# A change to a kernel

A Trainium2 kernel in Tile. Each change is traced through the code before it is run; then its result is given, and at the end why.

## The inputs

From the reference program:

~~~python
D_MODEL = 1024
BATCH = 1
SEQ = 512
DEPTH = 2
GRID_W = 64
CTX_LEN = 256
N_BRANCH = 4
BRANCH_W = 512
RW_HEADS = 8
RW_HEAD = 64
RW_C = RW_HEADS * RW_HEAD
RW_DECAY_LORA = 64
RW_ICLR_LORA = 64
RW_GN_EPS = 64e-5
RW_SHIFT_W = 3 * RW_C + RW_DECAY_LORA + RW_ICLR_LORA
CONV_CH = 512
CONV_K = 31
CONV_LN_EPS = 1e-5
WA_HEADS = 8
WA_KV_HEADS = 2
WA_HEAD = 64
WA_GROUP = WA_HEADS // WA_KV_HEADS
WINDOW = 128
BLOCK = 128
WA_SCALE = WA_HEAD ** -0.5
MLA_HEADS = 8
MLA_Q_RANK = 256
MLA_KV_RANK = 128
MLA_NOPE = 64
MLA_ROPE = 32
MLA_V = 64
MLA_SCALE = (MLA_NOPE + MLA_ROPE) ** -0.5
ROPE_BASE = 10000.0
NORM_EPS = 1e-6
IN_SPLITS = (
    ("rw", RW_SHIFT_W),
    ("cv_glu", 2 * CONV_CH),
    ("wa_q", WA_HEADS * WA_HEAD),
    ("wa_k", WA_KV_HEADS * WA_HEAD),
    ("wa_v", WA_KV_HEADS * WA_HEAD),
    ("mla_dq", MLA_Q_RANK),
    ("mla_dkv", MLA_KV_RANK),
    ("mla_kr", MLA_ROPE),
    ("z", N_BRANCH * BRANCH_W),
    ("gate", N_BRANCH * D_MODEL),
)
~~~

The reference program's inputs, by name, type and shape:

~~~text
x: float32 [1, 512, 1024]
c: float32 [1, 1024]
ctx: float32 [1, 256, 1024]
c_ctx: float32 [1024]
norm_w: float32 [2, 1024]
ada_w: float32 [2, 1024, 3072]
ada_b: float32 [2, 3072]
w_in: float32 [2, 1024, 10016]
rwkv_mu: float32 [2, 1664]
rwkv_w0: float32 [2, 2, 512]
rwkv_w_up: float32 [2, 2, 64, 512]
rwkv_a0: float32 [2, 2, 512]
rwkv_a_up: float32 [2, 2, 64, 512]
rwkv_k_k: float32 [2, 512]
rwkv_k_a: float32 [2, 512]
rwkv_r_k: float32 [2, 8, 64]
rwkv_gn_w: float32 [2, 512]
rwkv_gn_b: float32 [2, 512]
conv_w: float32 [2, 31, 512]
conv_b: float32 [2, 512]
conv_ln_w: float32 [2, 512]
conv_ln_b: float32 [2, 512]
attn_sink: float32 [2, 8]
mla_q_norm: float32 [2, 256]
mla_q_up: float32 [2, 256, 768]
mla_kv_norm: float32 [2, 128]
mla_kv_up: float32 [2, 128, 1024]
w_branch: float32 [2, 4, 512, 1024]
w_out: float32 [2, 1024, 1024]
final_norm_w: float32 [1024]
~~~

## The kernel

This version passes the check below. Parts that the changes do not touch are left out, as marked.

~~~python
import math
from contextlib import ExitStack
import numpy as np
import concourse.bass as bass
import concourse.tile as tile
from concourse import mybir
F32 = mybir.dt.float32
F32R = mybir.dt.float32r
BF16 = mybir.dt.bfloat16
AF = mybir.ActivationFunctionType
ALU = mybir.AluOpType
AX = mybir.AxisListType
PSUM = bass.MemoryType.PSUM
DRAM = bass.MemoryType.DRAM
D = 1024
KT = 8
TC, TX = 256, 512
TT_ = TC + TX
NL = 2
SEG_C, SEG_X = (0, TC), (TC, TT_)
C0 = math.exp(-0.5)
NCH = TT_ // 64
NCC = TC // 64
GT, GC, NG = 256, 4, 3
TILES = {}
def _tile_columns():
    cols = []
    def add(name, lst):
        TILES[name] = len(cols)
        cols.append(list(lst) + [-1] * (128 - len(lst)))
# ... lines 31 to 62 left out
def branch_rows(b, i):
    if b == 2:
        return list(range(64 * i, 64 * i + 64)) + list(range(64 * (4 + i), 64 * (4 + i) + 64))
    return list(range(128 * i, 128 * i + 128))
COLS = _tile_columns()
NT = len(COLS)
PAR = {}
def _par_layout():
    off = 0
    for name, n in (("nw", 8), ("adab", 24), ("mu", 13), ("w0", 8), ("a0", 8), ("kk", 4), ("ka", 4),
                    ("rk", 4), ("gnw", 4), ("gnb", 4), ("cb", 4), ("clw", 4), ("clb", 4), ("qn", 2),
                    ("kvn", 1), ("sink", 8), ("cw", 124), ("fnw", 8)):
        PAR[name] = (off, n)
        off += n
    return off
NPAR = _par_layout()
CST = {}
def _constants():
# ... lines 81 to 83 left out
    def add(name, a):
        nonlocal off
        CST[name] = (off, a.shape[1])
        parts.append(a.astype(f))
        off += a.shape[1]
# ... lines 89 to 92 left out
    add("mask", np.tile(np.concatenate([strict, incl], 1), (2, 1)))
    add("blk", np.kron(np.eye(2), np.ones((64, 64))))
    add("ones", np.ones((128, 128)))
    add("eye2", np.tile(np.eye(64), (2, 1)))
    add("scan", np.tile((np.arange(GT) % 64 != 0).astype(f)[None], (128, 1)))
    add("sel", (np.arange(128)[:, None] % 32 == np.arange(2)[None, :]).astype(f))
    return np.concatenate(parts, 1)
CONST = _constants()
NCONST = CONST.shape[1]
def _rope_tables():
# ... lines 103 to 105 left out
    def tab(q4):
        freqs = (np.float32(10000.0) ** (-np.arange(q4, dtype=f) / f(q4))).astype(f)
        cos, sin = np.zeros((4 * q4, TX), f), np.zeros((4 * q4, TX), f)
        for h in range(2):
            ang = pos[h][None, :] * freqs[:, None]
            for m in range(2):
                rows = slice(2 * q4 * h + q4 * m, 2 * q4 * h + q4 * (m + 1))
                cos[rows] = np.cos(ang)
                sin[rows] = np.sin(ang) * (-1 if m == 0 else 1)
        return cos, sin
# ... lines 116 to 125 left out
    return np.concatenate([np.tile(c, (2, 1)), np.tile(s, (2, 1)), m, rot, lo, hi], 1).astype(f)
ROPE = _rope_tables()
def pack(inp):
    f = np.float32
    A = {k: np.asarray(v) for k, v in inp.items()}
# ... lines 131 to 151 left out
    def put(name, a):
        o, n = PAR[name]
        par[:, :, o:o + n] = a.reshape(NL, n, 128).transpose(0, 2, 1)
# ... lines 155 to 169 left out
class Net:
    def __init__(self, es, tc, a, out, taps=None):
        self.es, self.tc, self.nc, self.a, self.out = es, tc, tc.nc, a, out
        self.taps = taps or {}
        self.uid = 0
        nc = self.nc
        self.cp = es.enter_context(tc.tile_pool(name="const", bufs=1))
        self.hp = es.enter_context(tc.tile_pool(name="hx", bufs=KT))
        self.wp = es.enter_context(tc.tile_pool(name="w", bufs=2))
        self.ps = es.enter_context(tc.tile_pool(name="ps", bufs=1, space=PSUM))
        self.dr = es.enter_context(tc.tile_pool(name="dr", bufs=1, space=DRAM))
        self.cst = self.cp.tile([128, NCONST], F32, name="cst")
        nc.sync.dma_start(self.cst, a["cst"])
    def n(self, s):
        self.uid += 1
        return f"{s}_{self.uid}"
    def c(self, name):
        o, n = CST[name]
        return self.cst[:, o:o + n]
    def pm(self, name, i=0, n=1):
        o, _ = PAR[name]
        return self.par[:, o + i:o + i + n]
    def pd(self, n=512):
        return self.ps.tile([128, n], F32, tag="d", name=self.n("d"), bufs=2)
    def psum(self, tag, shape, bufs):
        return self.pp.tile(shape, F32, tag=tag, name=self.n(tag), bufs=bufs)
    def pA(self, shape):
        return self.psum("A", shape, 3)
    def pB(self, shape):
        return self.psum("B", shape, 2)
    def pE(self, shape):
        return self.psum("E", shape, 1)
    def pS(self):
        return self.psum("S", [128, 1024], 2)
    def pT(self, shape):
        return self.psum("T", shape, 1)
    def tap(self, name, ap):
        if name in self.taps:
            self.nc.sync.dma_start(self.taps[name], ap)
    def split_w(self, src, n=1024):
        nc, tc = self.nc, self.tc
        out = []
        for o in range(0, n, 512):
            raw = self.wp.tile([128, 512], F32, tag="raw", name=self.n("raw"), bufs=3)
            hi = self.wp.tile([128, 512], F32R, tag="wh", name=self.n("wh"), bufs=3)
            lo = self.wp.tile([128, 512], F32R, tag="wl", name=self.n("wl"), bufs=3)
            with tc.high_priority(1000000):
                nc.sync.dma_start(raw, src[:, o:o + 512])
                nc.scalar.copy(hi, raw)
                nc.gpsimd.tensor_tensor(out=lo, in0=raw, in1=hi.bitcast(F32), op=ALU.subtract)
            out.append((hi, lo))
        return out
    def mm3(self, ps, wh, wl, xh, xl, first, last):
        mm = self.nc.tensor.matmul
        mm(ps, lhsT=wh, rhs=xh, start=first, stop=False)
        mm(ps, lhsT=wh, rhs=xl, start=False, stop=False)
        mm(ps, lhsT=wl, rhs=xh, start=False, stop=last)
    def dense(self, w, xs, segs):
        outs = []
        nk = len(xs)
        for s0, s1 in segs:
            ps = self.pd(s1 - s0)
            outs.append(ps)
            for h, (wh, wl) in enumerate(w):
                for i in range(4):
                    k, c = 4 * h + i, slice(128 * i, 128 * i + 128)
                    self.mm3(ps, wh[:, c], wl[:, c], xs[k][0][:, s0:s1], xs[k][1][:, s0:s1], k == 0, k == nk - 1)
        return outs
    def proj(self, l, name, segs):
        return self.dense(self.split_w(self.a["w_in"][l, TILES[name]]), self.hx, segs)
    def silu_c(self, xp):
        nc, cp = self.nc, self.cp
        cT = xp.tile([128, 16], F32, name="cT")
        nc.sync.dma_start(cT, self.a["cT"])
        th = xp.tile([128, 16], F32, name="cth")
        nc.scalar.activation(th, cT, AF.Tanh, scale=0.5)
        nc.vector.tensor_scalar(out=th, in0=th, scalar1=0.5, scalar2=0.5, op0=ALU.mult, op1=ALU.add)
        self.sc = cp.tile([128, KT, 32], F32, name="silc")
        nc.vector.memset(self.sc, 0.0)
        nc.vector.tensor_tensor(out=self.sc[:, :, 0:2], in0=cT.rearrange("p (k j) -> p k j", j=2),
                                in1=th.rearrange("p (k j) -> p k j", j=2), op=ALU.mult)
    def ada(self, pool, bufs, psum, l, fts, mod, par):
        nc = self.nc
        for ft in fts:
            bank = psum([128, 130])
            ps, pm = bank[:, :128], bank[:, 128:]
            for h in range(2):
                raw = pool.tile([128, 512], F32, tag="araw", name=self.n("ada"), bufs=bufs)
# ... lines 258 to 261 left out
            s = pool.tile([128, 128], F32, tag="adas", name=self.n("adas"), bufs=min(bufs, 2))
# ... lines 263 to 267 left out
    def ada_later(self, n=1):
        for _ in range(min(n, len(self.later))):
            self.ada(self.gp, 1, self.pT, *self.later.pop(0))
    def layer_params(self, l):
        nc, cp = self.nc, self.cp
        par = cp.tile([128, NPAR], F32, tag="par", name=f"par{l}", bufs=2)
        nc.sync.dma_start(par, self.a["par"][l])
        mod = cp.tile([128, 24, 2], F32, tag="mod", name=f"mod{l}", bufs=2)
        return par, mod
    def derived(self):
        nc = self.nc
        d = self.cp.tile([128, 64], F32, tag="dpar", name=self.n("dpar"), bufs=1)
        self.dp = {}
        off = 0
        for name, src, m, b in (("mu1", "mu", -1.0, 1.0), ("muh", "mu", 0.5, 0.0), ("w0h", "w0", 0.5, 0.0),
                                ("a0h", "a0", 0.5, 0.0), ("ka1", "ka", -0.5, 1.0), ("kah", "ka", 0.5, 0.0)):
            n = PAR[src][1]
            nc.vector.tensor_scalar(out=d[:, off:off + n], in0=self.pm(src, 0, n), scalar1=m, scalar2=b,
                                    op0=ALU.mult, op1=ALU.add)
            self.dp[name] = d[:, off:off + n]
            off += n
    def rstd(self, pool, sqs, scale, eps, segs, nm):
        nc = self.nc
        out = pool.tile([128, TT_], F32, tag="rstd", name=self.n(nm), bufs=1)
        for s0, s1 in segs:
            ps = self.pB([128, s1 - s0])
            for i, sq in enumerate(sqs):
                nc.tensor.matmul(ps, lhsT=self.c("ones"), rhs=sq[:, s0:s1], start=i == 0, stop=i == len(sqs) - 1)
            nc.vector.tensor_scalar(out=out[:, s0:s1], in0=ps, scalar1=scale, scalar2=eps, op0=ALU.mult, op1=ALU.add)
            nc.scalar.activation(out[:, s0:s1], out[:, s0:s1], AF.Sqrt)
            nc.vector.reciprocal(out[:, s0:s1], out[:, s0:s1])
        return out
    def norm_mod(self, l, xt):
        nc, tc = self.nc, self.tc
        with tc.tile_pool(name=f"nm{l}", bufs=2, reuse_waits="tile") as pool:
            A = self.cp.tile([128, KT, 2], F32, tag="modA", name=self.n("modA"), bufs=1)
            sqs = []
            for k in range(KT):
                sq = pool.tile([128, TT_], F32, tag="sq", name=self.n("sq"), bufs=2)
# ... lines 307 to 310 left out
            for k in range(KT):
                nc.vector.scalar_tensor_tensor(out=A[:, k], in0=self.mod[:, 8 + k, :], scalar=1.0,
                                               in1=self.pm("nw", k, 1).to_broadcast([128, 2]), op0=ALU.add, op1=ALU.mult)
                hi = self.hp.tile([128, TT_], F32R, tag="hxh", name=self.n("hxh"))
                lo = self.hp.tile([128, TT_], F32R, tag="hxl", name=self.n("hxl"))
                t = pool.tile([128, TT_], F32, tag="hxt", name=self.n("hxt"), bufs=3)
# ... lines 317 to 324 left out
    def shift_mix(self, rp, pss, segs, m, o):
        nc = self.nc
        for ps, (s0, s1) in zip(pss, segs):
            n = s1 - s0
            f = rp.tile([128, TX + 2], F32, tag="f", name=self.n("f"), bufs=1)
            nc.gpsimd.memset(f[:, 0:n + 2:n + 1], 0.0)
            nc.scalar.copy(f[:, 1:1 + n], ps)
            nc.gpsimd.tensor_tensor(out=o[:, s0:s1], in0=f[:, 0:n], in1=f[:, 2:2 + n], op=ALU.add)
            nc.scalar.activation(f[:, 1:1 + n], f[:, 1:1 + n], AF.Identity, scale=self.dp["mu1"][:, m:m + 1])
            nc.vector.scalar_tensor_tensor(out=o[:, s0:s1], in0=o[:, s0:s1], scalar=self.dp["muh"][:, m:m + 1],
                                           in1=f[:, 1:1 + n], op0=ALU.mult, op1=ALU.add)
    def rwkv(self, l, rp):
        nc = self.nc
        self.last = l == NL - 1
        both = (SEG_C, SEG_X)
        wa = rp.tile([128, TT_], F32, tag="wa", name=self.n("wa"), bufs=1)
# ... lines 341 to 344 left out
        def fill(n):
            for _ in range(min(n, len(units))):
                units.pop(0)()
        self.rwkv_proj(l, rp, 0)
        st = self.rwkv_state(l, rp, 0)
# ... lines 350 to 376 left out
    def rwkv_proj(self, l, rp, p):
        nc = self.nc
        both = (SEG_C, SEG_X)
        for i, nm in ((1, "k"), (2, "v"), (0, "r")):
            segs = (SEG_X,) if self.last and nm == "r" else both
            t = rp.tile([128, TT_], F32, tag="stg", name=self.n("stg"), bufs=1)
            self.shift_mix(rp, self.proj(l, f"{nm}{p}", segs), segs, 4 * i + p, t)
            d = self.dr.tile([128, TT_], F32, tag=f"{nm}mix", name=self.n(f"{nm}mix"), bufs=4)
            self.rkv[nm, p] = d
            nc.sync.dma_start(d[:, segs[0][0]:TT_], t[:, segs[0][0]:TT_])
    def rwkv_state(self, l, rp, p):
        nc = self.nc
        st = {"p": p, "KB": {}, "KR": {}, "v2": {}, "M": None, "o": {}, "c": None}
        st["wup"] = rp.tile([128, 2, 128], F32, tag="wup", name=self.n("wup"), bufs=1)
        nc.sync.dma_start(st["wup"], self.a["w_up"][l].rearrange("p (d c) -> p d c", d=2)[:, :, 128 * p:128 * p + 128])
        st["Dl"] = rp.tile([128, 2, NCH], F32, tag="Dl", name=self.n("Dl"), bufs=2)
        st["bon"] = self.dr.tile([128, TT_], F32, tag="bon", name=self.n("bon"), bufs=2)
        return st
    def rwkv_prep(self, rp, g, wa, st):
        nc = self.nc
        p = st["p"]
        s0, s1 = GT * g, GT * g + GT
        n = GT
        readout = not (self.last and g == 0)
        for x in ((0,) if g == 0 else (1, 2) if g == 1 else ()):
            st["KB"][x] = rp.tile([128, 2, GC, 2, 64], F32, tag="KB", name=self.n("KB"), bufs=4)
            st["KR"][x] = rp.tile([128, GC, 2, 2, 64], F32, tag="KR", name=self.n("KR"), bufs=4)
            st["v2"][x] = rp.tile([128, GC, 2, 64], F32, tag="v2", name=self.n("v2"), bufs=4)
        dest = (g, (0, 2, 1)[g])
        ch = lambda ap: ap.rearrange("p (c t) -> p c t", t=64)
        T = lambda nm, tag="tmp", bufs=4: rp.tile([128, GT], F32, tag=tag, name=self.n(nm), bufs=bufs)
        V, S, P = nc.vector, nc.scalar, nc.gpsimd
        col = lambda nm, i: self.pm(nm, i)
        dcol = lambda nm, i: self.dp[nm][:, i:i + 1]
        Dl = st["Dl"]
# ... lines 412 to 416 left out
        P.tensor_copy(st["v2"][dest[0]][:, :, 1, :], ch(v))
        S.copy(st["v2"][dest[1]][:, :, 0, :], ch(v)[:, ::-1, ::-1])
        sq = T("sq")
        S.activation(sq, k, AF.Square, scale=col("kk", p))
        ps = self.pE([128, n])
        nc.tensor.matmul(ps, lhsT=self.c("blk"), rhs=sq, start=True, stop=True)
        inv = T("inv")
        V.tensor_scalar(out=inv, in0=ps, scalar1=1e-24, scalar2=None, op0=ALU.max)
# ... lines 425 to 427 left out
        V.scalar_tensor_tensor(out=kk, in0=k, scalar=col("kk", p), in1=inv, op0=ALU.mult, op1=ALU.mult)
        kx, ky = T("kx"), T("ky")
        V.tensor_scalar(out=kx, in0=k, scalar1=dcol("kah", p), scalar2=None, op0=ALU.mult)
        V.tensor_scalar(out=ky, in0=k, scalar1=dcol("ka1", p), scalar2=None, op0=ALU.mult)
        kds = []
        for d in range(2):
# ... lines 434 to 452 left out
            L = T("L")
            V.tensor_tensor_scan(out=L, data0=self.c("scan"), data1=lw, initial=0.0, op0=ALU.mult, op1=ALU.add)
            E = rp.tile([128, GC, 65], F32, tag="E", name=self.n("E"), bufs=1)
# ... lines 456 to 475 left out
    def rwkv_gram(self, rp, st):
# ... lines 477 to 479 left out
        for c in range(0, NCH, 2):
            x, cl = c // GC, c % GC
            KB, KR = st["KB"][x], st["KR"][x]
            w = 64 if (self.last and x == 0) else 128
            G = rp.tile([128, 2, 2, 2, 128], F32, tag="G", name=self.n("G"), bufs=NCH // 2 + 1)
# ... lines 485 to 498 left out
    def rwkv_inverse(self, rp, st):
        nc = self.nc
        V, S, P = nc.vector, nc.scalar, nc.gpsimd
        Gs = st["G"]
        nb = 2 * NCH
        T = lambda nm, tag: rp.tile([128, 32, 32], F32, tag=tag, name=self.n(nm), bufs=1)
        AT, B, X = T("AT", "AT"), T("B", "B"), T("X", "X")
        P.memset(AT[:, :, nb:32], 0.0)
        for x, G in enumerate(Gs):
# ... lines 508 to 513 left out
        V.transpose(out=flat(B), in_=flat(AT))
        P.memset(X, 0.0)
        P.memset(flat(X)[:, ::33], 1.0)
        tmp = rp.tile([128, 256], F32, tag="Xt", name=self.n("Xt"), bufs=1)
# ... lines 518 to 523 left out
        U, TA = T("U", "AT"), T("TA", "B")
        V.transpose(out=TA.rearrange("p q s -> p s q"), in_=X)
        V.transpose(out=U.rearrange("p q t -> p t q"), in_=X.rearrange("p s t -> p t s"))
        Y = T("Y", "X")
        TM = rp.tile([128, nb, 64], F32, tag="TM", name=self.n("TM"), bufs=1)
# ... lines 529 to 535 left out
        for q0, q1 in ((0, 16), (16, 24)):
            ps = self.pA([128, q1 - q0, 32])
            for q in range(q0, q1):
                for d in range(2):
                    a, b = slice(64 * d, 64 * d + 32), slice(64 * d + 32, 64 * d + 64)
                    nc.tensor.matmul(ps[b, q - q0, :], lhsT=Gq[q // 4][a, q % 4, d, 32:64], rhs=TA[a, q, :],
                                     start=True, stop=True)
            for d in range(2):
                b = slice(64 * d + 32, 64 * d + 64)
                S.copy(Y[b, q0:q1, :], ps[b])
            ps = self.pA([128, q1 - q0, 32])
            for q in range(q0, q1):
                for d in range(2):
                    a, b = slice(64 * d, 64 * d + 32), slice(64 * d + 32, 64 * d + 64)
                    nc.tensor.matmul(ps[a, q - q0, :], lhsT=Y[b, q, :], rhs=TM[b, q, 32:64], start=True, stop=True)
            for d in range(2):
                a = slice(64 * d, 64 * d + 32)
                S.mul(TM[a, q0:q1, 32:64], ps[a], -1.0)
    def rwkv_chunk(self, rp, st, c):
        cur = st["c"] or self.chunk_front(rp, st, c)
        st["c"] = self.chunk_front(rp, st, c + 2) if c + 2 < NCH else None
        self.chunk_back(rp, st, c, *cur)
    def chunk_front(self, rp, st, c):
        nc = self.nc
        V, S, mm = nc.vector, nc.scalar, nc.tensor.matmul
        half = (slice(0, 64), slice(64, 128))
        ident = self.c("ident")
        g, cl = c // GC, c % GC
        KB, KR, v2, G, TM = st["KB"][g], st["KR"][g], st["v2"][g], st["G"][c // 2], st["TM"]
        T = lambda nm, shape, bufs=2: rp.tile(shape, F32, tag=nm, name=self.n(nm), bufs=bufs)
        psa = self.pA([128, 2, 2, 128])
        psb = self.pA([128, 2, 2, 128])
        for i in range(2):
            for d in range(2):
                nc.tensor.transpose(psa[:, i, d], KB[:, d, cl + i].rearrange("p a b -> p (a b)"), ident)
        for i in range(2):
            nc.tensor.transpose(psb[:, 0, i], KR[:, cl + i, 0].rearrange("p a b -> p (a b)"), ident)
            nc.tensor.transpose(psb[:, 1, i], v2[:, cl + i].rearrange("p a b -> p (a b)"), ident)
        KBt = T("KBt", [128, 2, 2, 2, 64])
        X = T("Xc", [128, 2, 2, 128], 1)
        VU = T("VU", [128, 2, 2, 2, 64])
        S.copy(KBt.rearrange("p i d j n -> p (i d j n)"), psa.rearrange("p i d n -> p (i d n)"))
        S.copy(X[:, :, :, 0:64], psb[:, 0].rearrange("p i (j n) -> p i j n", j=2))
        for d in range(2):
            h = half[1 - d]
            V.tensor_copy(VU[h, d], psb[h, 1].rearrange("p i (j v) -> p i j v", j=2))
        ps = self.pA([128, 2, 2, 64])
        for i in range(2):
            for j in range(2):
                for d in range(2):
                    h = half[1 - d]
                    mm(ps[half[d], i, j], lhsT=G[h, j, i, d, 0:64], rhs=VU[h, d, i, j], start=True, stop=True)
        S.mul(X[:, :, :, 64:128], ps, -1.0)
        ps = self.pA([128, 2, 2, 128])
        for i in range(2):
            for j in range(2):
                for d in range(2):
                    h = half[d]
                    mm(ps[h, i, j], lhsT=TM[h, 2 * c + 2 * j + i, :], rhs=X[h, i, j, :], start=True, stop=True)
        W = T("W", [128, 2, 2, 64], 1)
        V.tensor_copy(W, ps[:, :, :, 0:64])
        for d in range(2):
            h = half[d]
            S.copy(VU[h, d], ps[h, :, :, 64:128])
        return KBt, VU, W
    def chunk_back(self, rp, st, c, KBt, VU, W):
        nc, tc = self.nc, self.tc
        V, S, mm = nc.vector, nc.scalar, nc.tensor.matmul
        half = (slice(0, 64), slice(64, 128))
        g, cl = c // GC, c % GC
        KR, G, Dl = st["KR"][g], st["G"][c // 2], st["Dl"]
        T = lambda nm, shape, bufs=2: rp.tile(shape, F32, tag=nm, name=self.n(nm), bufs=bufs)
        read = not (self.last and g == 0)
        PT = T("PT", [128, 2, 2, 64])
        RT = T("RT", [128, 2, 2, 64])
        pps = [self.pB([128, 2, 2, 64]) for d in range(2)]
        for x in range(2 if read else 1):
            for i in range(2):
                for j in range(2):
                    for d in range(2):
                        h = half[d]
                        mm(pps[d][half[j], x, i], lhsT=W[h, i, j],
                           rhs=G[h, j, i, d, 64:128] if x else KBt[h, i, d, j], start=True, stop=True)
        for d, pp in enumerate(pps):
            V.tensor_tensor(out=PT[:, d], in0=self.c("eye2").unsqueeze(1).to_broadcast([128, 2, 64]), in1=pp[:, 0],
                            op=ALU.subtract)
            if read:
                V.tensor_tensor(out=RT[:, d], in0=KR[:, cl:cl + 2, 1, d, :], in1=pp[:, 1], op=ALU.subtract)
        ps = self.pB([128, 2, 2, 64])
        for i in range(2):
            for d in range(2):
                for j in range(2):
                    mm(ps[half[j], d, i], lhsT=KBt[:, i, d, j], rhs=VU[:, d, i, j], start=True, stop=True)
        Q = T("Q", [128, 2, 2, 64])
        V.tensor_tensor(out=Q, in0=ps, in1=Dl[:, :, c:c + 2].unsqueeze(3).to_broadcast([128, 2, 2, 64]), op=ALU.mult)
        Ms = []
        for i in range(2):
            M = st["M"]
            Ms.append(M)
            if c + i == NCH - 1:
                break
            if M is None:
                st["M"] = Q[:, :, 0]
                continue
            pm = self.pB([128, 2, 64])
            for d in range(2):
                for j in range(2):
                    mm(pm[half[j], d], lhsT=PT[half[j], d, i], rhs=M[half[j], d], start=True, stop=True)
            M2 = T("M", [128, 2, 64], 2)
            for d in range(2):
                V.scalar_tensor_tensor(out=M2[:, d], in0=pm[:, d], scalar=Dl[:, d, c + i:c + i + 1], in1=Q[:, d, i],
                                       op0=ALU.mult, op1=ALU.add)
            st["M"] = M2
        if not read:
            return
        po = self.pB([128, 2, 2, 64])
        with tc.manual_schedule(engines={mybir.EngineType.PE}):
            for i in range(2):
                m0 = Ms[i]
                for d in range(2):
                    for j in range(2):
                        mm(po[half[j], d, i], lhsT=VU[:, d, i, j], rhs=G[:, j, i, d, 64:128],
                           start=True, stop=m0 is None)
                    if m0 is not None:
                        for j in range(2):
                            mm(po[half[j], d, i], lhsT=m0[half[j], d], rhs=RT[half[j], d, i], start=False, stop=True)
        sg, e0, e1 = (0, 0, NCC) if g == 0 else (1, NCC, NCH)
        if c == e0:
            st["o"][sg] = rp.tile([128, 64 * (e1 - e0)], F32, tag=f"o{sg}", name=self.n("o"), bufs=1)
        o = st["o"][sg]
        for d in range(2):
# ... lines 667 to 669 left out
            if c < (e0 + e1) // 2:
                S.copy(dst, po[:, d])
            else:
                V.tensor_tensor(out=dst, in0=dst, in1=po[:, d], op=ALU.add)
    def rwkv_post(self, rp, p, st):
        nc = self.nc
        V, S = nc.vector, nc.scalar
        for g in range(1 if self.last else 0, NG):
# ... lines 678 to 681 left out
            ps = self.pB([128, n])
            nc.tensor.matmul(ps, lhsT=self.c("blk"), rhs=x, start=True, stop=True)
            V.scalar_tensor_tensor(out=x, in0=ps, scalar=-1.0 / 64, in1=x, op0=ALU.mult, op1=ALU.add)
            sq = rp.tile([128, n], F32, tag="gsq", name=self.n("gsq"), bufs=1)
            S.activation(sq, x, AF.Square)
            ps = self.pB([128, n])
            nc.tensor.matmul(ps, lhsT=self.c("blk"), rhs=sq, start=True, stop=True)
            V.tensor_scalar(out=sq, in0=ps, scalar1=1.0 / 64, scalar2=64e-5, op0=ALU.mult, op1=ALU.add)
            S.activation(sq, sq, AF.Sqrt)
            V.reciprocal(sq, sq)
            V.tensor_tensor(out=x, in0=x, in1=sq, op=ALU.mult)
            S.activation(x, x, AF.Identity, bias=self.pm("gnb", p), scale=self.pm("gnw", p))
            bv = rp.tile([128, n], F32, tag="gsq", name=self.n("bl"), bufs=1)
            nc.sync.dma_start(bv, st["bon"][:, s0:s1])
            V.tensor_tensor(out=x, in0=x, in1=bv, op=ALU.add)
            nc.sync.dma_start(self.y[0][:, p, s0:s1], x)
    def side_units(self, l, rp):
        nc = self.nc
        V, S = nc.vector, nc.scalar
        both = (SEG_C, SEG_X)
        full = both if l < NL - 1 else (SEG_X,)
        self.sp, self.cv = {}, {}
        def store(name, t, segs):
            self.sp[name] = self.dr.tile([128, TT_], F32, tag="sp" + name, name=self.n("sp" + name), bufs=1)
            s0, s1 = segs[0][0], segs[-1][1]
            nc.sync.dma_start(self.sp[name][:, s0:s1], t[:, s0:s1])
        def plain(name, segs):
            t = rp.tile([128, TT_], F32, tag="stg", name=self.n("stg"), bufs=1)
            for ps, (s0, s1) in zip(self.proj(l, name, segs), segs):
                S.copy(t[:, s0:s1], ps)
            store(name, t, segs)
        def glu(i):
            t = rp.tile([128, TT_], F32, tag="stg", name=self.n("stg"), bufs=1)
            for ps, (s0, s1) in zip(self.proj(l, f"gb{i}", full), full):
                S.activation(t[:, s0:s1], ps, AF.Tanh, scale=0.5)
            for ps, (s0, s1) in zip(self.proj(l, f"ga{i}", full), full):
                V.scalar_tensor_tensor(out=t[:, s0:s1], in0=t[:, s0:s1], scalar=1.0, in1=ps,
                                       op0=ALU.add, op1=ALU.mult)
            store(f"u{i}", t, full)
            self.conv_taps(l, rp, i)
        def gate(b, i):
            t = rp.tile([128, TT_], F32, tag="stg", name=self.n("stg"), bufs=1)
            for ps, (s0, s1) in zip(self.proj(l, f"z{b}{i}", full), full):
                S.activation(t[:, s0:s1], ps, AF.Tanh, scale=0.5)
                V.scalar_tensor_tensor(out=t[:, s0:s1], in0=t[:, s0:s1], scalar=1.0, in1=ps,
                                       op0=ALU.add, op1=ALU.mult)
            store(f"z{b}{i}", t, full)
# ... lines 729 to 733 left out
    def conv_taps(self, l, rp, i):
        nc, tc = self.nc, self.tc
        V, S = nc.vector, nc.scalar
        with tc.high_priority(-1000000):
            self.cv[i] = self.dr.tile([128, TT_], F32, tag=f"cv{i}", name=self.n("cv"), bufs=1)
            for s0, s1 in (SEG_C, SEG_X) if l < NL - 1 else (SEG_X,):
                n = s1 - s0
                u = rp.tile([128, TX + 30], F32, tag="cu", name=self.n("cu"), bufs=1)
# ... lines 742 to 744 left out
                acc = rp.tile([128, TX], F32, tag="cacc", name=self.n("cacc"), bufs=1)[:, :n]
# ... lines 746 to 752 left out
    def conv_norm(self, l, cp):
        nc = self.nc
        V, S = nc.vector, nc.scalar
        segs = (SEG_X, SEG_C) if l < NL - 1 else (SEG_X,)
        ln = self.cp.tile([128, 8], F32, tag="lnh", name=self.n("lnh"), bufs=1)
        o = PAR["clw"][0]
        V.tensor_scalar(out=ln, in0=self.par[:, o:o + 8], scalar1=0.5, scalar2=None, op0=ALU.mult)
        y = self.y[1]
        for s0, s1 in segs:
            n = s1 - s0
            xs = []
            for i in range(4):
                x = cp.tile([128, TX], F32, tag="cx", name=self.n("cx"), bufs=4)[:, :n]
# ... lines 766 to 772 left out
            for i in range(4):
                V.scalar_tensor_tensor(out=xs[i], in0=ps, scalar=-1.0 / 512, in1=xs[i], op0=ALU.mult, op1=ALU.add)
                sq = cp.tile([128, TX], F32, tag="ctmp", name=self.n("csq"), bufs=1)[:, :n]
                S.activation(sq, xs[i], AF.Square)
                nc.tensor.matmul(pv, lhsT=self.c("ones"), rhs=sq, start=i == 0, stop=i == 3)
            r = cp.tile([128, TX], F32, tag="crs", name=self.n("crs"), bufs=1)[:, :n]
# ... lines 779 to 781 left out
            for i in range(4):
# ... lines 783 to 785 left out
                th = cp.tile([128, TX], F32, tag="ctmp", name=self.n("cth"), bufs=1)[:, :n]
# ... lines 787 to 789 left out
    def softmax(self, ap, rows, scale, sink=None):
        nc = self.nc
        V, S = nc.vector, nc.scalar
        n = len(rows)
        st = ap.tile([128, 6, 4], F32, tag="st", name=self.n("st"), bufs=3)
        m, nm, tot, e = st[:, 0], st[:, 1], st[:, 2], st[:, 3]
        for i, (scores, P) in enumerate(rows):
# ... lines 797 to 809 left out
        for i, (_, P) in enumerate(rows):
            V.tensor_scalar(out=P, in0=P, scalar1=st[:, 4, i:i + 1], scalar2=None, op0=ALU.mult)
    def pt_copy(self, out, in_):
        self.alt = getattr(self, "alt", 0) + 1
        if self.alt % 2:
            self.nc.scalar.copy(out, in_)
        else:
            self.nc.vector.tensor_copy(out, in_)
    def window(self, l, ap):
        nc = self.nc
        V, S, P_ = nc.vector, nc.scalar, nc.gpsimd
        both = (SEG_C, SEG_X)
        full = both if l < NL - 1 else (SEG_X,)
        ident = self.c("ident")
        rt = ap.tile([128, 2 * TX + 384], F32, tag="rope", name=self.n("rope"), bufs=1)
# ... lines 825 to 827 left out
        mk = ap.tile([128, 3, 128], BF16, tag="wmask", name=self.n("wmask"), bufs=1)
        V.tensor_copy(mk[:, 0:2], rt[:, 2 * TX + 128:].rearrange("p (a b) -> p a b", a=2))
        V.tensor_copy(mk[:, 2], ident)
        sk8 = self.cp.tile([128, 8], F32, tag="sk8", name=self.n("sk8"), bufs=1)
        V.tensor_scalar(out=sk8, in0=self.pm("sink", 0, 8), scalar1=8.0, scalar2=None, op0=ALU.mult)
        def rope(x):
            ps = self.pS()[:, :TX]
            nc.tensor.matmul(ps, lhsT=rot, rhs=x, start=True, stop=True)
            t = ap.tile([128, TX], F32, tag="rtmp", name=self.n("rtmp"), bufs=1)
            V.tensor_tensor(out=t, in0=ps, in1=sin, op=ALU.mult)
            V.tensor_tensor(out=x, in0=x, in1=cos, op=ALU.mult)
            P_.tensor_tensor(out=x, in0=x, in1=t, op=ALU.add)
        k = ap.tile([128, TT_], F32, tag="ak", name=self.n("ak"), bufs=1)
        nc.sync.dma_start(k, self.sp["ak"])
        rope(k[:, TC:])
        v = ap.tile([128, TT_], F32, tag="av", name=self.n("av"), bufs=1)
        nc.sync.dma_start(v, self.sp["av"])
        vt = ap.tile([128, 6, 128], F32, tag="avt", name=self.n("avt"), bufs=1)
# ... lines 846 to 866 left out
        def readout(Ps, kblocks, kv, acc, dst):
            rows = slice(64 * kv, 64 * kv + 64)
            for x, kb in enumerate(kblocks):
# ... lines 870 to 872 left out
                PT = ap.tile([128, 512], F32, tag="aPT", name=self.n("aPT"), bufs=2)
# ... lines 874 to 876 left out
            if kv:
                st = ap.tile([128, 4, 128], F32, tag="aO", name=self.n("aO"), bufs=1)
                S.copy(st, acc)
                nc.sync.dma_start(dst, st)
        for seg in full[::-1]:
# ... lines 882 to 884 left out
            for i in range(4):
                q = ap.tile([128, TX], F32, tag="aq", name=self.n("aq"), bufs=4)[:, :s1 - s0]
# ... lines 887 to 891 left out
            for b in range(nb):
# ... lines 893 to 895 left out
                for kv in range(2):
                    rows = slice(64 * kv, 64 * kv + 64)
                    Ps = [ap.tile([128, 640], F32, tag="aP", name=self.n("aP"), bufs=8)[:, :128 * len(kblocks)]
# ... lines 899 to 908 left out
    def hilo(self, pool, src, tag, rows=128, bufs=1):
        n = src.shape[-1]
        hi = pool.tile([128, n], F32R, tag=tag + "h", name=self.n(tag + "h"), bufs=bufs)
        lo = pool.tile([128, n], F32R, tag=tag + "l", name=self.n(tag + "l"), bufs=bufs)
        self.nc.scalar.copy(hi[:rows], src)
        self.nc.vector.tensor_tensor(out=lo[:rows], in0=src, in1=hi[:rows].bitcast(F32), op=ALU.subtract)
        return hi, lo
    def mla(self, l, ap):
        nc = self.nc
        V, S, P_ = nc.vector, nc.scalar, nc.gpsimd
        both = (SEG_C, SEG_X)
        full = both if l < NL - 1 else (SEG_X,)
        ident = self.c("ident")
        rp = ap.tile([128, TX], F32, tag="rope", name=self.n("ropem"), bufs=1)
        nc.sync.dma_start(rp, self.a["rope"][:, 2 * TX:3 * TX])
        def load(name, s0, s1, tag):
            t = ap.tile([128, s1 - s0], F32, tag=tag, name=self.n(name), bufs=1)
            nc.sync.dma_start(t, self.sp[name][:, s0:s1])
            return t
        def weights(src, tag):
            w = ap.tile([128, src.shape[-1]], F32, tag="mPT", name=self.n("mw"), bufs=2)
            nc.sync.dma_start(w, src)
            return self.hilo(ap, w, tag)
        def normed(names, s0, s1, par):
            xs = [load(nm, s0, s1, tag) for nm, tag in zip(names, ("mqh", "mql"))]
            n = s1 - s0
            r = ap.tile([128, n], F32, tag="mO", name=self.n("mrs"), bufs=1)
            ps = self.pS()[:, :n]
            for i, x in enumerate(xs):
                sq = ap.tile([128, n], F32, tag="mtmp", name=self.n("msq"), bufs=1)
# ... lines 939 to 946 left out
        ckh = ap.tile([128, TT_], F32R, tag="ckh", name=self.n("ckh"), bufs=1)
        ckl = ap.tile([128, TT_], F32R, tag="ckl", name=self.n("ckl"), bufs=1)
        for s0, s1 in both:
# ... lines 950 to 952 left out
        vt = ap.tile([128, 6, 512], F32, tag="mvt", name=self.n("mvt"), bufs=1)
# ... lines 954 to 959 left out
        Kh = ap.tile([128, TT_], F32R, tag="mKh", name=self.n("mKh"), bufs=1)
        Kl = ap.tile([128, TT_], F32R, tag="mKl", name=self.n("mKl"), bufs=1)
        rr = slice(64, 96)
        kr = load("kr", TC, TT_, "mqh")
        t = ap.tile([128, TX], F32, tag="mtmp", name=self.n("mt"), bufs=1)
        V.tensor_tensor(out=t[rr], in0=kr[96:128], in1=rp[96:128], op=ALU.mult)
        V.tensor_tensor(out=kr[rr], in0=kr[rr], in1=rp[rr], op=ALU.mult)
        V.tensor_tensor(out=kr[rr], in0=kr[rr], in1=t[rr], op=ALU.add)
        S.copy(Kh[rr, TC:], kr[rr])
        V.tensor_tensor(out=Kl[rr, TC:], in0=kr[rr], in1=Kh[rr, TC:].bitcast(F32), op=ALU.subtract)
        kc = load("kr", 0, TC, "mqh")
        S.copy(Kh[rr, :TC], kc[rr])
        V.tensor_tensor(out=Kl[rr, :TC], in0=kc[rr], in1=Kh[rr, :TC].bitcast(F32), op=ALU.subtract)
        pending = []
        def readout(Ps, h, nb, nk, s0, s1):
# ... lines 975 to 977 left out
            for kb in range(nk):
# ... lines 979 to 981 left out
                PT = ap.tile([128, n], F32, tag="mPT", name=self.n("mPT"), bufs=2)
# ... lines 983 to 985 left out
            st = ap.tile([128, n], F32, tag="mO", name=self.n("mO"), bufs=1)
            S.copy(st[rows], acc[rows])
            nc.sync.dma_start(self.y[3][rows, h // 2, s0:s1], st[rows])
        for s0, s1 in full[::-1]:
# ... lines 990 to 995 left out
            for hp in range(4):
                qw = weights(self.a["q_up"][l][:, 512 * hp:512 * hp + 512], "mw")
                kuh, kul = weights(self.a["kv_up"][l][:, 128 * hp:128 * hp + 128], "mku")
                for hh in range(2):
# ... lines 1000 to 1012 left out
                    qf = ap.tile([128, n], F32, tag="mtmp", name=self.n("mqf"), bufs=1)
# ... lines 1014 to 1021 left out
                    def scores(b):
                        bs = slice(128 * b, 128 * b + 128)
                        ps = self.pS()
                        for k0 in range(0, t1, 512):
                            k1 = min(k0 + 512, t1)
                            self.mm3(ps[:, k0:k1], qh[0:96, bs], ql[0:96, bs], Kh[0:96, k0:k1], Kl[0:96, k0:k1], True, True)
                        return ps[:, :t1]
                    Ps = []
                    for b in range(nb):
                        P = ap.tile([128, TT_], F32, tag="mP", name=self.n("mP"), bufs=7)[:, :t1]
# ... lines 1032 to 1038 left out
    def merge(self, l, mp, gp, order):
        nc = self.nc
        V, S, P_ = nc.vector, nc.scalar, nc.gpsimd
# ... lines 1042 to 1044 left out
        for b in order:
            us = []
            for i in range(4):
                y = gp.tile([128, TT_], F32, tag="yl", name=self.n("yl"), bufs=1)
                nc.sync.dma_start(y[:, t0:t1], self.y[b][:, i, t0:t1])
                zt = gp.tile([128, TT_], F32, tag="zt", name=self.n("zt"), bufs=1)
                nc.sync.dma_start(zt[:, t0:t1], self.sp[f"z{b}{i}"][:, t0:t1])
                V.tensor_tensor(out=zt[:, t0:t1], in0=zt[:, t0:t1], in1=y[:, t0:t1], op=ALU.mult)
                uh = gp.tile([128, TT_], F32R, tag="uh", name=self.n("uh"), bufs=4)
                ul = gp.tile([128, TT_], F32R, tag="ul", name=self.n("ul"), bufs=4)
# ... lines 1055 to 1057 left out
            for f in range(8):
                th = gp.tile([128, TT_], F32, tag="gt", name=self.n("gt"), bufs=2)
# ... lines 1060 to 1063 left out
                if first:
                    m[f] = mp.tile([128, TT_], F32, tag="m", name=self.n("m"), bufs=8)
# ... lines 1066 to 1072 left out
        for f in range(8):
            hi = self.hp.tile([128, TT_], F32R, tag="hxh", name=self.n("mh"))
            lo = self.hp.tile([128, TT_], F32R, tag="hxl", name=self.n("ml"))
# ... lines 1076 to 1078 left out
        g = self.cp.tile([128, 8, 2], F32, tag="g4", name=self.n("g4"), bufs=1)
        V.tensor_scalar(out=g, in0=self.mod[:, 16:24, :], scalar1=0.25, scalar2=None, op0=ALU.mult)
        xn = []
        for f in range(8):
            x = gp.tile([128, TT_], F32, tag="yl", name=self.n("xr"), bufs=1)
            nc.sync.dma_start(x[:, t0:t1], self.x_res[f][:, t0:t1])
            o = mp.tile([128, TT_], F32, tag="m", name=self.n("xn"), bufs=8)
# ... lines 1086 to 1091 left out
    def run(self):
        nc, tc, a = self.nc, self.tc, self.a
        self.y = [self.dr.tile([128, 4, TT_], F32, name=f"y{b}") for b in range(4)]
        xt, held = [], ExitStack()
        xp = held.enter_context(tc.tile_pool(name="x0", bufs=1))
        self.silu_c(xp)
        for k in range(KT):
            t = xp.tile([128, TT_], F32, name=f"x{k}")
# ... lines 1100 to 1103 left out
        for l in range(NL):
            self.par, self.mod = nxt
            self.derived()
            with tc.tile_pool(name=f"ps0{l}", bufs=1, space=PSUM, reuse_waits="tile") as self.pp:
# ... lines 1108 to 1111 left out
            with tc.tile_pool(name=f"p1{l}", bufs=4, reuse_waits="tile") as rp, \
                    tc.tile_pool(name=f"ps1{l}", bufs=1, space=PSUM, reuse_waits="tile") as self.pp:
# ... lines 1114 to 1120 left out
            mp = held.enter_context(tc.tile_pool(name=f"m{l}", bufs=1, reuse_waits="tile"))
            with tc.tile_pool(name=f"g{l}", bufs=1, reuse_waits="tile") as gp:
                self.gp = gp
                with tc.tile_pool(name=f"ps2{l}", bufs=1, space=PSUM, reuse_waits="tile") as self.pp:
                    with tc.tile_pool(name=f"w{l}", bufs=1, reuse_waits="tile") as ap:
                        self.conv_norm(l, ap)
                        self.window(l, ap)
                    with tc.tile_pool(name=f"l{l}", bufs=1, reuse_waits="tile") as ap:
# ... lines 1129 to 1133 left out
            if l < NL - 1:
                x1 = self.dr.tile([KT, 128, TT_], F32, name="x1")
# ... lines 1136 to 1138 left out
        with tc.tile_pool(name="fin", bufs=1, reuse_waits="tile") as fp, \
                tc.tile_pool(name="psf", bufs=1, space=PSUM, reuse_waits="tile") as self.pp:
            sqs = []
            for k in range(KT):
                sq = fp.tile([128, TT_], F32, tag="sq", name=self.n("fsq"), bufs=2)
# ... lines 1144 to 1146 left out
            for k in range(KT):
                t = fp.tile([128, TX], F32, tag="fo", name=self.n("fo"), bufs=2)
# ... lines 1149 to 1152 left out
FILL = (4, 5, 5, 8, 8)
WA_SCALE = 64 ** -0.5
MLA_SCALE = 96 ** -0.5
def kernel(**inputs):
# ... lines 1157 to 1160 left out
    aps = {k: nc.dram_tensor(f"in_{k}", v.shape, mybir.dt.from_np(v.dtype), kind="ExternalInput").ap()
           for k, v in arrays.items()}
    out = nc.dram_tensor("out_y", (KT, 128, TX), F32, kind="ExternalOutput").ap()
# ... lines 1164 to 1169 left out
~~~

## The check

Each version is built for the chip and then run in the instruction-level simulator with its race detector on. The run must end, and the outputs must be finite and agree with the reference within bounds. A version can fail by a data race, a semaphore race, a deadlock, NaN or inf, wrong values, a read of memory that it has not written, or a refusal by the build. The simulator fills memory that was never written with NaN and refuses most reads of bytes that still belong to an earlier tile. Tile gives a tile its slot at its first write; tiles of one tag take their slots in the order in which the code first writes them, while other ready work may be reordered; a deadlock over slots is found when the kernel is built.

## Change 1, to the kernel above

~~~diff
--- before.py
+++ after.py
@@ -196,7 +196,7 @@
     def pA(self, shape):
         return self.psum("A", shape, 3)
     def pB(self, shape):
-        return self.psum("B", shape, 2)
+        return self.psum("B", shape, 1)
     def pE(self, shape):
         return self.psum("E", shape, 1)
     def pS(self):
@@ -290,7 +290,7 @@
         nc = self.nc
         out = pool.tile([128, TT_], F32, tag="rstd", name=self.n(nm), bufs=1)
         for s0, s1 in segs:
-            ps = self.pB([128, s1 - s0])
+            ps = self.psum("R", [128, s1 - s0], 2)
             for i, sq in enumerate(sqs):
                 nc.tensor.matmul(ps, lhsT=self.c("ones"), rhs=sq[:, s0:s1], start=i == 0, stop=i == len(sqs) - 1)
             nc.vector.tensor_scalar(out=out[:, s0:s1], in0=ps, scalar1=scale, scalar2=eps, op0=ALU.mult, op1=ALU.add)
@@ -561,94 +561,76 @@
         half = (slice(0, 64), slice(64, 128))
         ident = self.c("ident")
         g, cl = c // GC, c % GC
-        KB, KR, v2, G, TM = st["KB"][g], st["KR"][g], st["v2"][g], st["G"][c // 2], st["TM"]
+        KB, v2, G = st["KB"][g], st["v2"][g], st["G"][c // 2]
         T = lambda nm, shape, bufs=2: rp.tile(shape, F32, tag=nm, name=self.n(nm), bufs=bufs)
         psa = self.pA([128, 2, 2, 128])
-        psb = self.pA([128, 2, 2, 128])
+        psb = self.pA([128, 2, 2, 2, 64])
         for i in range(2):
             for d in range(2):
                 nc.tensor.transpose(psa[:, i, d], KB[:, d, cl + i].rearrange("p a b -> p (a b)"), ident)
         for i in range(2):
-            nc.tensor.transpose(psb[:, 0, i], KR[:, cl + i, 0].rearrange("p a b -> p (a b)"), ident)
-            nc.tensor.transpose(psb[:, 1, i], v2[:, cl + i].rearrange("p a b -> p (a b)"), ident)
+            nc.tensor.transpose(psb[:, 0, i].rearrange("p a b -> p (a b)"),
+                                v2[:, cl + i].rearrange("p a b -> p (a b)"), ident)
         KBt = T("KBt", [128, 2, 2, 2, 64])
-        X = T("Xc", [128, 2, 2, 128], 1)
         VU = T("VU", [128, 2, 2, 2, 64])
+        X0 = T("X0", [128, 2, 2, 64])
         S.copy(KBt.rearrange("p i d j n -> p (i d j n)"), psa.rearrange("p i d n -> p (i d n)"))
-        S.copy(X[:, :, :, 0:64], psb[:, 0].rearrange("p i (j n) -> p i j n", j=2))
         for d in range(2):
             h = half[1 - d]
-            V.tensor_copy(VU[h, d], psb[h, 1].rearrange("p i (j v) -> p i j v", j=2))
-        ps = self.pA([128, 2, 2, 64])
+            V.tensor_copy(VU[h, d], psb[h, 0])
         for i in range(2):
             for j in range(2):
                 for d in range(2):
                     h = half[1 - d]
-                    mm(ps[half[d], i, j], lhsT=G[h, j, i, d, 0:64], rhs=VU[h, d, i, j], start=True, stop=True)
-        S.mul(X[:, :, :, 64:128], ps, -1.0)
-        ps = self.pA([128, 2, 2, 128])
-        for i in range(2):
-            for j in range(2):
-                for d in range(2):
-                    h = half[d]
-                    mm(ps[h, i, j], lhsT=TM[h, 2 * c + 2 * j + i, :], rhs=X[h, i, j, :], start=True, stop=True)
-        W = T("W", [128, 2, 2, 64], 1)
-        V.tensor_copy(W, ps[:, :, :, 0:64])
-        for d in range(2):
-            h = half[d]
-            S.copy(VU[h, d], ps[h, :, :, 64:128])
-        return KBt, VU, W
-    def chunk_back(self, rp, st, c, KBt, VU, W):
+                    mm(psb[half[d], 1, i, j], lhsT=G[h, j, i, d, 0:64], rhs=VU[h, d, i, j], start=True, stop=True)
+        S.mul(X0, psb[:, 1], -1.0)
+        return KBt, VU, X0
+    def chunk_back(self, rp, st, c, KBt, VU, X0):
         nc, tc = self.nc, self.tc
-        V, S, mm = nc.vector, nc.scalar, nc.tensor.matmul
+        V, S, P, mm = nc.vector, nc.scalar, nc.gpsimd, nc.tensor.matmul
         half = (slice(0, 64), slice(64, 128))
         g, cl = c // GC, c % GC
-        KR, G, Dl = st["KR"][g], st["G"][c // 2], st["Dl"]
+        KR, G, TM, Dl = st["KR"][g], st["G"][c // 2], st["TM"], st["Dl"]
         T = lambda nm, shape, bufs=2: rp.tile(shape, F32, tag=nm, name=self.n(nm), bufs=bufs)
         read = not (self.last and g == 0)
-        PT = T("PT", [128, 2, 2, 64])
-        RT = T("RT", [128, 2, 2, 64])
-        pps = [self.pB([128, 2, 2, 64]) for d in range(2)]
-        for x in range(2 if read else 1):
-            for i in range(2):
-                for j in range(2):
-                    for d in range(2):
-                        h = half[d]
-                        mm(pps[d][half[j], x, i], lhsT=W[h, i, j],
-                           rhs=G[h, j, i, d, 64:128] if x else KBt[h, i, d, j], start=True, stop=True)
-        for d, pp in enumerate(pps):
-            V.tensor_tensor(out=PT[:, d], in0=self.c("eye2").unsqueeze(1).to_broadcast([128, 2, 64]), in1=pp[:, 0],
-                            op=ALU.subtract)
-            if read:
-                V.tensor_tensor(out=RT[:, d], in0=KR[:, cl:cl + 2, 1, d, :], in1=pp[:, 1], op=ALU.subtract)
-        ps = self.pB([128, 2, 2, 64])
-        for i in range(2):
-            for d in range(2):
-                for j in range(2):
-                    mm(ps[half[j], d, i], lhsT=KBt[:, i, d, j], rhs=VU[:, d, i, j], start=True, stop=True)
-        Q = T("Q", [128, 2, 2, 64])
-        V.tensor_tensor(out=Q, in0=ps, in1=Dl[:, :, c:c + 2].unsqueeze(3).to_broadcast([128, 2, 2, 64]), op=ALU.mult)
         Ms = []
         for i in range(2):
             M = st["M"]
             Ms.append(M)
+            D = Dl[:, :, c + i:c + i + 1]
+            bank = self.pB([128, 2, 512])
+            z = bank[:, :, 0:64]
+            u, q = (bank[:, x, 64:192].rearrange("p (a b) -> p a b", a=2) for x in range(2))
+            X = X0[:, i]
+            if M is not None:
+                for j in range(2):
+                    for d in range(2):
+                        mm(z[half[d], j], lhsT=KR[half[j], cl + i, 0, d, :], rhs=M[half[j], d], start=True, stop=True)
+                X = T("Xc", [128, 2, 64])
+                V.tensor_tensor(out=X, in0=X0[:, i], in1=z, op=ALU.subtract)
+            for j in range(2):
+                for d in range(2):
+                    h = half[d]
+                    mm(u[h, j], lhsT=TM[h, 2 * c + 2 * j + i, :], rhs=X[h, j], start=True, stop=True)
+            S.copy(VU[half[0], 0, i], u[half[0]])
+            V.tensor_copy(VU[half[1], 1, i], u[half[1]])
             if c + i == NCH - 1:
                 break
-            if M is None:
-                st["M"] = Q[:, :, 0]
-                continue
-            pm = self.pB([128, 2, 64])
             for d in range(2):
                 for j in range(2):
-                    mm(pm[half[j], d], lhsT=PT[half[j], d, i], rhs=M[half[j], d], start=True, stop=True)
-            M2 = T("M", [128, 2, 64], 2)
+                    mm(q[half[j], d], lhsT=KBt[:, i, d, j], rhs=VU[:, d, i, j], start=True, stop=True)
+            st["M"] = M2 = T("M", [128, 2, 64], 3)
+            if M is None:
+                V.tensor_tensor(out=M2, in0=q, in1=D.to_broadcast([128, 2, 64]), op=ALU.mult)
+                continue
+            MD = T("MD", [128, 2, 64])
+            P.tensor_tensor(out=MD, in0=M, in1=D.to_broadcast([128, 2, 64]), op=ALU.mult)
             for d in range(2):
-                V.scalar_tensor_tensor(out=M2[:, d], in0=pm[:, d], scalar=Dl[:, d, c + i:c + i + 1], in1=Q[:, d, i],
+                V.scalar_tensor_tensor(out=M2[:, d], in0=q[:, d], scalar=D[:, d], in1=MD[:, d],
                                        op0=ALU.mult, op1=ALU.add)
-            st["M"] = M2
         if not read:
             return
-        po = self.pB([128, 2, 2, 64])
+        po = self.pA([128, 2, 2, 64])
         with tc.manual_schedule(engines={mybir.EngineType.PE}):
             for i in range(2):
                 m0 = Ms[i]
@@ -658,7 +640,8 @@
                            start=True, stop=m0 is None)
                     if m0 is not None:
                         for j in range(2):
-                            mm(po[half[j], d, i], lhsT=m0[half[j], d], rhs=RT[half[j], d, i], start=False, stop=True)
+                            mm(po[half[j], d, i], lhsT=m0[half[j], d], rhs=KR[half[j], cl + i, 1, d, :],
+                               start=False, stop=True)
         sg, e0, e1 = (0, 0, NCC) if g == 0 else (1, NCC, NCH)
         if c == e0:
             st["o"][sg] = rp.tile([128, 64 * (e1 - e0)], F32, tag=f"o{sg}", name=self.n("o"), bufs=1)
@@ -679,12 +662,12 @@
             s0, s1 = GT * g, GT * g + GT
             b = 0 if g == 0 else s0 - TC
             x = st["o"][min(g, 1)][:, b:b + n]
-            ps = self.pB([128, n])
+            ps = self.pE([128, n])
             nc.tensor.matmul(ps, lhsT=self.c("blk"), rhs=x, start=True, stop=True)
             V.scalar_tensor_tensor(out=x, in0=ps, scalar=-1.0 / 64, in1=x, op0=ALU.mult, op1=ALU.add)
             sq = rp.tile([128, n], F32, tag="gsq", name=self.n("gsq"), bufs=1)
             S.activation(sq, x, AF.Square)
-            ps = self.pB([128, n])
+            ps = self.pE([128, n])
             nc.tensor.matmul(ps, lhsT=self.c("blk"), rhs=sq, start=True, stop=True)
             V.tensor_scalar(out=sq, in0=ps, scalar1=1.0 / 64, scalar2=64e-5, op0=ALU.mult, op1=ALU.add)
             S.activation(sq, sq, AF.Sqrt)
~~~

### Trace

1. The hunks in order.
- `pB`: tag "B" goes from 2 slots to 1.
- `rstd`: its PSUM tile moves to a new tag "R", 2 slots, [128, 256] or [128, 512].
- `chunk_front`: `psb` becomes [128,2,2,2,64] (tag "A"). The `KR` transposes, `X`, `W` and two `pA` tiles go. The `G`×`VU` product lands in `psb[:, 1]`. New tile `X0` has 2 slots.
- `chunk_back`: `PT`, `RT`, `Q`, `pps`, `pm` go. Each `i` takes one `bank` [128,2,512] of tag "B" holding `z`, `u`, `q`. New tags are "Xc" (2), "MD" (2), and "M" (3 slots). `po` moves to "A". The readout uses `KR[..., 1, d, :]`.
- `rwkv_post`: both PSUM tiles move from "B" to "E".

2. Does PSUM fit? "d" holds 2 banks. In `ps1`, "A" is 3 × 2048 B = 3 banks, "B" is 1 × 4096 B = 2 banks and "E" is 1. The sum is 2+3+2+1 = 8, the same as before (B was 2 × 1). "R" takes 2 banks where "B" took 2, in `ps0` and `psf` by the pools passed to the norm code. Callers of `rstd` lie in omitted lines of norm_mod and run; these, and any other caller of `pB` in omitted lines, are not guessed at.

3. Slots. Both `rwkv_post` tiles of "E": the first is read by the `scalar_tensor_tensor` into `x` before the second is written, and no later line needs it. In `chunk_back`, `bank` for i=1 needs the readers of `bank` i=0, the last being the `M2` write, which needs nothing from i=1. For "M" at c=2, `Ms` = [M after chunk 1, M after chunk 2], and a third tile (after chunk 3) is written before the readout: three live tiles, three slots. At c=4 the first new tile takes the slot freed by the c=2 readout. "A" runs psa, psb, psa, psb, po, psa, psb, po from c=0; each `po` in this run follows tiles whose readers sit in `chunk_front`. No cycle appears.

4. `chunk_front`, banks. `psb` is 2·2·2·64·4 = 2048 B, one bank. The matmuls `mm(psb[half[d], 1, i, j], lhsT=G[h, j, i, d, 0:64], rhs=VU[h, d, i, j])` use row tile h = half[1-d] and write partitions half[d]. d=0: rows 64–127, output partitions 0–63. d=1: rows 0–63, output 64–127. Each row tile keeps its own quadrants. Every matmul has `start=True`, which clears bits only; the transposed v in `psb[:, 0]` was already copied by `V.tensor_copy(VU[h, d], psb[h, 0])`, which these matmuls depend on. `X0` reads `psb[:, 1]`, fully written by i, j, d in {0,1}. Closed.

5. Addresses inside `bank`. A row is 1024 fp32: index x=0 is the first bank, x=1 the second. `z[:, j]` is bank j, columns 0:64. `u` is bank 0, columns 64:192. `q` is bank 1, columns 64:192.

6. The `z` matmuls, first run at c=0, i=1 (at i=0 `M` is None). `mm(z[half[d], j], lhsT=KR[half[j], cl + i, 0, d, :], rhs=M[half[j], d])` has row tile half[j] and writes bank j. j=0: rows 0–63 into bank 0, partitions 0–63 then 64–127. j=1: rows 64–127 into bank 1. The question is whether two row tiles write one bank × quadrant together. The Trainium skill, "PSUM — Partial Sum Buffer", states that two TensorE writes from different row tiles of one tiling mode into one bank × quadrant collide. Here j selects both row tile and bank, so the four writes stay apart.

7. The `u` matmuls: rows half[d], output partitions half[d], bank 0. Among themselves each quadrant sees one row tile. Against `z`: `z` j=0, d=1 wrote bank 0, partitions 64–127 from rows 0–63, and `u` d=1 writes bank 0, partitions 64–127 from rows 64–127. `u` reads `X`, written by `V.tensor_tensor(out=X, in0=X0[:, i], in1=z, ...)`, which waits for all `z` writes. That line orders the pair through VectorE. Across trips, the single "B" slot makes the next `z` wait for the release of the earlier `bank`.

8. The `q` matmuls use all 128 rows and write bank 1. They read `VU[:, d, i, j]`, whose half[d] rows come from the copies of `u`, which follow `X` and so follow the read of `z` in bank 1. d=0 waits on the ScalarE copy, d=1 on the VectorE copy. These two copies read bank 0 in quadrants 0–1 and 2–3 respectively, and Tile tracks both within one tile. No overlap with `q`'s bank.

9. The readout `po`, now one "A" bank. Full-row matmuls write `po[half[j], d, i]` with `start=True`, then `lhsT=m0[half[j], d]` adds from row tile half[j] into partitions half[j]. The loop order and partition pattern are unchanged; only the right operand differs. Within a quadrant each group finishes before the next start. `KR[half[j], cl + i, 1, d, :]` and `m0[half[j], d]` share a start partition. In the last layer with g=0 the function returns first, so unwritten r is not read. `KR[..., 0, ...]` was read before by the removed transpose.

10. Operand legality. `X`'s instruction has one PSUM input, `z`, with a step of 512 elements to the next bank of the same partition, inside the tile's row. `M2` reads `q` from PSUM and `MD`, `D` from SBUF, all from partition 0. GpSimd reads `M` and `Dl` and writes `MD`, all SBUF. `D[:, d]` is [128,1], and `D.to_broadcast([128, 2, 64])` widens [128,2,1].

11. The arithmetic. Write T for `TM`, K for the transposed `KR[.,0]`, B for the half[d] rows of `KBt`. Old: W = TᵀK, U0 = TᵀX0, Q = D·(KBtᵀ[V;U0]), PT = I − WᵀB, M2 = D·(M − BᵀW M) + Q. New: z = K M, with output rows the tokens in half[d] and layout [j] matching `X0[:, i]`. U = Tᵀ(X0 − K M) = U0 − W M. M2 = D·q + D·M with q = KBtᵀ[V;U], which equals the old sum. Old readout: VUᵀG + Mᵀ(R − WᵀG). New: Uᵀ carries −(W M)ᵀG and Mᵀ R is added, the same value. At c=0, i=0, `X = X0[:, 0]` and M2 = D·q, the old `Q[:, :, 0]`. At c=10, i=1 (chunk 11 = NCH−1), `VU` is completed before the `break`, so the readout finds it written.

12. Removed waits. The old `VU` copy from the TM product moved into `chunk_back`, ahead of both its readers. `chunk_front` for c+2 writes the other `VU`, `KBt`, `X0` slot; c+4 reuses the first after the c readout. SBUF use falls: "Xc" shrinks from 2048 B to 1024 B, PT, RT, Q, W go, and X0 (2048 B), MD (1024 B) and one M slot come.

13. Weighing. No printed line yields a certain fault. The riskiest new accesses are the mixed row tiles in `bank`: the `z` writes are separated by the bank index j, and `z` against `u` is closed by the `V.tensor_tensor(out=X, ...)` line. What remains possible is an omitted caller holding two "B" tiles with one slot, or an extra "B" or "R" use in a full PSUM pool. The forecast is a pass.

Verdict before the run: it passes the check (chance of passing: 77 in 100).

### Result

The version passed the check.

## Why change 1 passed

A near version failed with a data race:

~~~text
PsumBankConflict: PSUM bank conflict (core 0): PE WRITE(B_438_2553) and the earlier PE WRITE(B_438_2553) both use PSUM bank 6, partitions 0-31, and nothing orders them: the earlier instruction is PE instruction #1118 and engine PE is only synchronized with PE instructions through #1107. PSUM collision: two Tensor Engine matmuls from different row tiles (stationary operands at SBUF partitions 64 and 0, tiling mode 64x64) write the same PSUM bank quadrant (partitions 0-63 and 0-63) without ordering. The PE array runs different row tiles of one tiling mode concurrently; on trn2 this is NRT error 1004 (PSUM_COLLISION) at 4 or more fp32 columns per matmul and silently wrong sums at 1-2 columns.
[cut]
~~~

From that version to this one (the hunks that bear on the fault; 3 others are left out):

~~~diff
--- before.py
+++ after.py
@@ -560,24 +558,33 @@
     def chunk_front(self, rp, st, c):
         nc = self.nc
+        V, S, mm = nc.vector, nc.scalar, nc.tensor.matmul
         half = (slice(0, 64), slice(64, 128))
         ident = self.c("ident")
         g, cl = c // GC, c % GC
-        KB, v2 = st["KB"][g], st["v2"][g]
+        KB, v2, G = st["KB"][g], st["v2"][g], st["G"][c // 2]
         T = lambda nm, shape, bufs=2: rp.tile(shape, F32, tag=nm, name=self.n(nm), bufs=bufs)
         psa = self.pA([128, 2, 2, 128])
-        psb = self.pA([128, 2, 128])
+        psb = self.pA([128, 2, 2, 2, 64])
         for i in range(2):
             for d in range(2):
                 nc.tensor.transpose(psa[:, i, d], KB[:, d, cl + i].rearrange("p a b -> p (a b)"), ident)
         for i in range(2):
-            nc.tensor.transpose(psb[:, i], v2[:, cl + i].rearrange("p a b -> p (a b)"), ident)
+            nc.tensor.transpose(psb[:, 0, i].rearrange("p a b -> p (a b)"),
+                                v2[:, cl + i].rearrange("p a b -> p (a b)"), ident)
         KBt = T("KBt", [128, 2, 2, 2, 64])
         VU = T("VU", [128, 2, 2, 2, 64])
-        nc.scalar.copy(KBt.rearrange("p i d j n -> p (i d j n)"), psa.rearrange("p i d n -> p (i d n)"))
+        X0 = T("X0", [128, 2, 2, 64])
+        S.copy(KBt.rearrange("p i d j n -> p (i d j n)"), psa.rearrange("p i d n -> p (i d n)"))
         for d in range(2):
             h = half[1 - d]
-            nc.vector.tensor_copy(VU[h, d], psb[h].rearrange("p i (j v) -> p i j v", j=2))
-        return KBt, VU
-    def chunk_back(self, rp, st, c, KBt, VU):
+            V.tensor_copy(VU[h, d], psb[h, 0])
+        for i in range(2):
+            for j in range(2):
+                for d in range(2):
+                    h = half[1 - d]
+                    mm(psb[half[d], 1, i, j], lhsT=G[h, j, i, d, 0:64], rhs=VU[h, d, i, j], start=True, stop=True)
+        S.mul(X0, psb[:, 1], -1.0)
+        return KBt, VU, X0
+    def chunk_back(self, rp, st, c, KBt, VU, X0):
         nc, tc = self.nc, self.tc
         V, S, P, mm = nc.vector, nc.scalar, nc.gpsimd, nc.tensor.matmul
@@ -592,16 +599,14 @@
             Ms.append(M)
             D = Dl[:, :, c + i:c + i + 1]
-            z, u, q = self.pB([128, 2, 64]), self.pB([128, 2, 64]), self.pB([128, 2, 64])
-            with tc.manual_schedule(engines={mybir.EngineType.PE}):
+            bank = self.pB([128, 2, 512])
+            z = bank[:, :, 0:64]
+            u, q = (bank[:, x, 64:192].rearrange("p (a b) -> p a b", a=2) for x in range(2))
+            X = X0[:, i]
+            if M is not None:
                 for j in range(2):
                     for d in range(2):
-                        h = half[1 - d]
-                        mm(z[half[d], j], lhsT=G[h, j, i, d, 0:64], rhs=VU[h, d, i, j], start=True, stop=M is None)
-                    if M is not None:
-                        for d in range(2):
-                            mm(z[half[d], j], lhsT=KR[half[j], cl + i, 0, d, :], rhs=M[half[j], d],
-                               start=False, stop=True)
-            X = T("Xc", [128, 2, 64])
-            S.mul(X, z, -1.0)
+                        mm(z[half[d], j], lhsT=KR[half[j], cl + i, 0, d, :], rhs=M[half[j], d], start=True, stop=True)
+                X = T("Xc", [128, 2, 64])
+                V.tensor_tensor(out=X, in0=X0[:, i], in1=z, op=ALU.subtract)
             for j in range(2):
                 for d in range(2):
~~~

The exposed place is the state product `z` in `chunk_back`. The rule comes from the Trainium skill, "PSUM — Partial Sum Buffer", and the message repeats it: two matmuls from different row tiles of one tiling mode must not write one bank quadrant unordered.

In the near version `z` was `self.pB([128, 2, 64])`, 512 B in one bank. For j=0, d=0, `lhsT=G[h, j, i, d, 0:64]` has its stationary operand at partition 64 and `lhsT=KR[half[j], cl + i, 0, d, :]` at partition 0. Both write partitions 0-63 of a "B" tile, as in the message. The j=1, d=0 matmuls, stationary at partition 64, meet the j=0 `KR` matmul in the same bank and partitions, so the message fits more than one pair, all in `z`; `manual_schedule` gave issue order only.

Two lines remove this. The `G` product moved to `psb[half[d], 1, i, j]`, where each row tile keeps its own partitions. `bank = self.pB([128, 2, 512])` with `z = bank[:, :, 0:64]` steps j by 512 fp32, 2048 B, one bank, so row tile `half[j]` writes bank j alone. The `KR` matmul keeps the same operands here and the bank stride protects it; a one-bank `z` with only the `G` product moved is not run.

`u` meets `z` in bank 0, partitions 64-127, from another row tile; `V.tensor_tensor(out=X, in0=X0[:, i], in1=z, ...)` orders them. The simulator pass settles nothing about the chip.

The trace in hindsight. Step 6 decided it, with steps 4 and 7: j selects both row tile and bank, and the `X` line orders `z` before `u`. The figures of step 12 stand: `X0` has two slots of 2·2·64·4 = 1024 B, 2048 B in all, and "Xc" has 2 × 512 B. Step 1 is false once: it calls "Xc" and "M" new tags, but both existed before, with 1 and 2 slots; only "MD" is new in `chunk_back`. Step 2 rested on left-out lines of `run` and `norm_mod` for the pools of "R", and step 11 inferred the contents of `KR` and `TM` from the old code. The pass settles PSUM space, "B" slots and values.

To carry over. When 64-row matmuls are regrouped into a shared PSUM tile, list row tile, bank and output partitions for each one. Two different row tiles of one tiling mode on one bank quadrant need, for example, separate banks, a dependency through another engine or an explicit drain, since TensorE issue order does not separate them.
